# A change to a kernel

A Trainium2 kernel in raw Bass for eight cores. Each change is traced through the code before it is run; then its result is given, and at the end why.

## The inputs

From the reference program:

~~~python
D_MODEL = 1024
BATCH = 8
SEQ = 2048
DEPTH = 1
DEC_BATCH = 128
DEC_SEQ = 4
PAST_LEN = 16384
PAGE_SIZE = 128
D_MIX = D_MODEL
HEAD_DIM = 64
D_ATTN = D_MIX // 2
N_HEADS = D_ATTN // HEAD_DIM
N_KV_HEADS = 2
N_REP = N_HEADS // N_KV_HEADS
D_KV = N_KV_HEADS * HEAD_DIM
D_SSM = D_MIX - D_ATTN
SSM_GROUP = 16
N_SSM_GROUPS = D_SSM // SSM_GROUP
SSM_STATE = 64
WINDOW = 128
BLOCK = WINDOW
NUM_BUCKETS = 32
MAX_DISTANCE = 128
D_FF = 2816
D_IN = D_ATTN + 2 * D_KV + D_SSM
RMS_EPS = 1e-6
NEG_INF = -1e30
DT_MIN = 0.001
DT_MAX = 0.1
kernel_name = 'hymba_swa_sink_s5_macaron_step'
def setup_inputs(seed: int = 0) -> dict:
    key = jax.random.key(seed)
    ks = iter(jax.random.split(key, 40))
    f32 = jnp.float32
    def nrm(shape, scale):
        return jax.random.normal(next(ks), shape, f32) * scale
    w_buf = min(WINDOW, PAST_LEN)
    L, G, P, C = DEPTH, N_SSM_GROUPS, SSM_STATE, SSM_GROUP
    inp = {}
    inp['x_prompt'] = nrm((BATCH, SEQ, D_MODEL), 1.0)
    inp['x_sample'] = nrm((DEC_BATCH, DEC_SEQ, D_MODEL), 1.0)
    inp['cache_k'] = nrm((L, DEC_BATCH, w_buf, N_KV_HEADS, HEAD_DIM), 1.0)
    inp['cache_v'] = nrm((L, DEC_BATCH, w_buf, N_KV_HEADS, HEAD_DIM), 1.0)
    inp['state_ssm_re'] = nrm((L, DEC_BATCH, G, P), 0.3)
    inp['state_ssm_im'] = nrm((L, DEC_BATCH, G, P), 0.3)
    inp['rel_bias'] = nrm((NUM_BUCKETS, N_HEADS), 0.5)
    inp['ffn1_norm'] = 1.0 + nrm((L, D_MODEL), 0.01)
    inp['ffn1_w_gate'] = nrm((L, D_MODEL, D_FF), D_MODEL ** -0.5)
    inp['ffn1_w_up'] = nrm((L, D_MODEL, D_FF), D_MODEL ** -0.5)
    inp['ffn1_w_down'] = nrm((L, D_FF, D_MODEL), D_FF ** -0.5)
    inp['mix_norm'] = 1.0 + nrm((L, D_MODEL), 0.01)
    inp['w_in'] = nrm((L, D_MODEL, D_IN), D_MODEL ** -0.5)
    inp['sinks'] = nrm((L, N_HEADS), 0.5)
    inp['log_dt'] = jax.random.uniform(next(ks), (L, G), f32, math.log(DT_MIN), math.log(DT_MAX))
    inp['a_re'] = -0.5 + nrm((L, G, P), 0.01)
    inp['a_im'] = math.pi * jnp.arange(P, dtype=f32) + nrm((L, G, P), 0.01)
    inp['b_re'] = nrm((L, G, P, C), (2.0 * C) ** -0.5)
    inp['b_im'] = nrm((L, G, P, C), (2.0 * C) ** -0.5)
    inp['c_re'] = nrm((L, G, C, P), (2.0 * P) ** -0.5)
    inp['c_im'] = nrm((L, G, C, P), (2.0 * P) ** -0.5)
    inp['d_skip'] = nrm((L, D_SSM), 0.5)
    inp['w_glu'] = nrm((L, D_SSM, D_SSM), D_SSM ** -0.5)
    inp['b_glu'] = nrm((L, D_SSM), 0.01)
    inp['w_out'] = nrm((L, D_MIX, D_MODEL), D_MIX ** -0.5)
    inp['ffn2_norm'] = 1.0 + nrm((L, D_MODEL), 0.01)
    inp['ffn2_w_gate'] = nrm((L, D_MODEL, D_FF), D_MODEL ** -0.5)
    inp['ffn2_w_up'] = nrm((L, D_MODEL, D_FF), D_MODEL ** -0.5)
    inp['ffn2_w_down'] = nrm((L, D_FF, D_MODEL), D_FF ** -0.5)
    inp['final_norm'] = 1.0 + nrm((D_MODEL,), 0.01)
    return inp
~~~

## The kernel

This version passes the check below. Parts that the changes do not touch are left out, as marked.

~~~python
import contextlib
import numpy as np
import concourse.bass as bass
import concourse.mybir as mybir
from concourse.ap import AP as _AP
from concourse.bass_utils import run_bass_kernel_spmd
F32 = mybir.dt.float32
BF16 = mybir.dt.bfloat16
I32 = mybir.dt.int32
AF = mybir.ActivationFunctionType
ALU = mybir.AluOpType
NCORES = 8
D = 1024
KC = 8
DFF = 2816
NJ = 22
NJH = 11
# ... lines 18 to 22 left out
HALF = [[0, 1], [2, 3, 4]]
HBASE = [0, 1024]
HLEN = [1024, 1088]
HN = 256
NXB = 8
# ... lines 28 to 33 left out
GATE_BANK = (0, 1, 4)
UP_BANK = (2, 3, 5)
# ... lines 36 to 64 left out
    def add(self, name, step):
        sig = Sig(self.es.enter_context(self.nc.semaphore("s_" + name)), step)
        self.every.append(sig)
        return sig
    def dma(self, name):
        if name not in self.dmas:
            self.dmas[name] = self.add("d_" + name, 16)
        return self.dmas[name]
# ... lines 73 to 76 left out
    def matmul(self, *a, **k):
        return self
# ... lines 79 to 85 left out
    def wait_ge(self, sig, key):
        if self.counting:
            return
        v = sig.at[key]
        if self.upto.get(sig, 0) < v:
            self.upto[sig] = v
            self.e.wait_ge(sig.sem, v)
    def after(self, toks):
        for sig, key in toks:
            self.wait_ge(sig, key)
# ... lines 96 to 101 left out
    def pump(self, us, cap=1e9):
# ... lines 103 to 120 left out
class Mem:
# ... lines 122 to 172 left out
    def alloc(self):
# ... lines 174 to 176 left out
        self.hB = sb("hB_s", [128, KC * 1088], BF16)
# ... lines 178 to 204 left out
        self.norms = sb("norms_s", [128, 4, KC], F32)
        self.ones = sb("ones_s", [128, 128], BF16)
# ... lines 207 to 211 left out
        self.ps = [self.es.enter_context(nc.psum_tensor("ps%d" % i, [128, 512], F32))[:] for i in range(6)]
        y = self.es.enter_context(nc.psum_tensor("psy", [128, 1024], F32))
        self.att = y[:, :].rearrange("p (h d r q) -> p h d r q", h=2, d=2, r=4)
        self.ps.append(y[:, 0:512])
        self.ps.append(y[:, 512:1024])
        self.psY = y[:, :].rearrange("p (l n) -> p l n", l=4)
        self.sg = [self.sgt[:, 0:512], self.sgt[:, 512:1024]]
        self.pT = [self.sgt[:, 256 * i:256 * i + 256].bitcast(BF16) for i in range(4)]
        self.rt = [self.rtt[:, 0:512], self.rtt[:, 512:1024]]
# ... lines 221 to 224 left out
        self.ux = [m[:, 1088 * (i + 1):1088 * (i + 1) + 1024].rearrange("p (a n) -> p a n", a=4) for i in range(4)]
        self.kvbuf = self.yS[0][:, 0:1024].bitcast(F32)
        self.q = m[:, 5440:9792].rearrange("p (r t) -> p r t", r=4)
        self.kT = m[:, 9792:11904]
        self.vtok = m[:, 11904:14080].rearrange("p (b n) -> p b n", n=128)
# ... lines 230 to 235 stand in the diff
        self.wkv = k3(at[:, 2048:4096])
        self.wq = [k3(at[:, 4096:5120]), k3(at[:, 5120:6144]), k3(self.wm[:, 0:1024]), k3(self.wm[:, 1024:2048])]
        self.wglu = self.wm[:, :].rearrange("p (k n) -> p k n", k=4)
        v2 = lambda ap: ap.rearrange("p (r n) -> p r n", r=2)
        self.tab, self.Pb, self.Qb, self.Tb, self.Xb, self.gt, self.wo_own = [], [], [], [], [], [], []
        for half in range(2):
            w = self.hf[half]
            wf = w[:, 0:5120].bitcast(F32)
            self.tab.append([v2(wf[:, 0:512]), v2(wf[:, 512:1024])])
            self.Pb.append(v2(wf[:, 1024:1536]))
            self.Qb.append(v2(wf[:, 1536:2048]))
            self.Tb.append(v2(wf[:, 2048:2560]))
            self.Xb.append([v2(w[:, 5120 + 520 * i:5120 + 520 * i + 520]) for i in range(5)] + [v2(self.xbx[:, 520 * i:520 * i + 520]) for i in range(NXB - 5)])
            self.gt.append(w[:, 0:4096].bitcast(F32).rearrange("p (o n) -> p o n", o=4))
            self.wo_own.append([w[:, (7 - c) * HLEN[half]:(7 - c) * HLEN[half] + 1024] for c in range(4)])
        wB = self.hB[:, 5640:7688].bitcast(F32)
# ... lines 252 to 256 left out
        S = self.hB[:, :].bitcast(F32)
# ... lines 258 to 261 left out
        R = self.R = self.mix[:, :].bitcast(F32)
# ... lines 263 to 272 left out
        self.kc = R[:, 5984:6240].bitcast(BF16).rearrange("p (k t n) -> p k t n", k=4, t=4)
# ... lines 274 to 293 left out
    def hs(self, kc, ti):
        hf = 0 if ti < 2 else 1
        t0, n = TT[ti]
        return self.h3[hf][:, kc, t0 - HBASE[hf]:t0 - HBASE[hf] + n]
    def as_(self, jj, ti):
        hf = 0 if ti < 2 else 1
        t0, n = TT[ti]
        return self.a3[:, jj, t0 - HBASE[hf]:t0 - HBASE[hf] + n]
    def xpart(self, ap, ti, k0, nk, o=0, n=None):
        t0, nt = TT[ti]
        n = nt if n is None else n
        return ap[:, KC * t0 + k0 * nt:KC * t0 + (k0 + nk) * nt].rearrange("p (k n) -> p k n", k=nk)[:, :, o:o + n]
    def xs(self, kc, ti, o=0, n=None):
        return self.xpart(self.xT[:, :], ti, kc, 1, o, n)[:, 0, :]
    def weight(self, buf, n):
        if buf[0] == 'ring':
            return self.wf[buf[1]][:, 0:n]
        if buf[0] == 'spare':
            return self.wm[:, 0:n]
        return self.mix[:, 1408 * buf[1]:1408 * buf[1] + n]
# ... lines 314 to 316 left out
            return d["wgu%d" % (item[1] + 1)][item[2]].rearrange("p g k n -> p (g k n)"), 2048
        return d["wd%d" % (item[1] + 1)][item[2], item[3]].rearrange("p j n -> p (j n)"), NJH * 128
NORM_ST = (0, 2, 3, 5)
def xtok(S, st, kc, ti, o=0):
    if st == 0:
# ... lines 322 to 328 stand in the diff
        self.pace = pace
        self.steps = []
        self.bank = [[] for _ in range(8)]
        self.sg = [[], []]
        self.rt = [[], []]
# ... lines 334 to 338 left out
        for f, half in ((0, 0), (0, 1), (1, 0), (1, 1)):
            for h in range(2):
                self.items += [('gu', f, h * NJH + jj) for jj in range(NJH)]
# ... lines 342 to 344 left out
        self.ready = []
# ... lines 346 to 351 left out
        self.h_done = None
# ... lines 353 to 357 left out
    def add(self, *step):
        self.steps.append(step)
    def wload(self, after=()):
        if self.nxt < len(self.items):
            m, i = self.nxt, self.ring_next % 3
            self.nxt += 1
            self.ring_next += 1
            self.add('wload', m, ('ring', i), self.items[m], list(self.ring[i]) + list(after))
            self.ready.append((('ring', i), (self.S.dma('wf%d' % i), m)))
    def wload_spare(self, after):
        m = self.nxt
        self.nxt += 1
        self.add('wload', m, ('spare',), self.items[m], list(after))
        self.ready.append((('spare',), (self.S.dma('spare'), m)))
    def wload_own(self, c):
        self.add('wload', 'own%d' % c, ('mix', c), ('d', 1, 1, c), [self.mixed_end])
        self.w_own[c] = (('mix', c), (self.S.dma('wl%d' % c), 'own%d' % c))
    def wfree(self, buf, tok):
        if buf[0] == 'spare':
            self.wm = [[tok], [tok]]
            return
        self.ring[buf[1]] = [tok]
        self.wload()
    def load_x(self, ti, k0, nk, after=()):
        self.add('x', ti, k0, nk, list(after))
# ... lines 383 to 394 stand in the diff
        rb = (ti + (o > 0)) % 2
        if split:
            self.add('mp', gi, ti, bank, o, n, rb, self.bank[bank], self.rt[rb])
            self.bank[bank] = self.rt[rb] = [(S.ln, (gi, ti, o))]
            yield None
            yield None
        self.add('ms', gi, ti, bank, o, n, rb, self.bank[bank], self.rt[rb], split)
        self.bank[bank] = [(S.ln, (gi, ti, o))]
        yield None
        for kc in range(KC):
            self.add('row', gi, ti, kc, o, n, rb)
            self.rt[rb] = [(S.row, (gi, ti, kc, o))]
            yield 0.15 + 0.6 * n / 512.0
    def norm_first_b(self):
        for ti in HALF[1]:
            for kc in range(KC):
                self.square(0, kc, ti)
                yield 0.7 * TT[ti][1] / 512.0
        for i, ti in enumerate(HALF[1]):
            yield from self.norm_fin(0, ti, 6 + i % 2)
    def final_gen(self, half):
        for i, ti in enumerate(HALF[half]):
            yield None
            yield from self.final_tile(ti, 6 + i % 2, split=True)
    def final_tile(self, ti, bank, o=0, n=None, split=False):
        n = TT[ti][1] if n is None else n
        kc = 0
        for c in self.norm_fin(3, ti, bank, o, n, split):
            if c is not None:
# ... lines 424 to 427 left out
    def ffn(self, f, half, pre=None, last=False):
        S = self.S
        tiles = HALF[half]
        cnt = 0
        for h in range(2):
            order = [[(jj, ti)] for jj in range(NJH) for ti in tiles]
# ... lines 434 to 451 stand in the diff
                n = TT[ti][1]
                if sets is not None and idx < len(sets):
                    bk = sets[idx]
                else:
                    bk = [cnt % 2]
                    cnt += 1
                parts = []
                for (jj, ti), s in zip(grp, bk):
                    key = (f, half, h, jj, ti)
                    parts.append((key, s, wts[jj], self.bank[GATE_BANK[s]], self.bank[UP_BANK[s]], self.sg[s % 2]))
# ... lines 462 to 468 stand in the diff
                    if left[key[3]] == 0:
                        self.wfree(wt[0], self.h_done)
                for _ in grp:
                    yield 'g', h, 16 * n / 2400.0 + 0.04
            if h == 1:
                self.hfree[half] = [self.h_done]
# ... lines 475 to 479 left out
            nb = 4 if h == 1 or pre is not None or last else 2
            st = 1 + h + 3 * f
            for c in range(KC):
                wt = self.ready.pop(0)
                for ti in tiles:
                    self.down(f, half, h, c, ti, wt, cnt % nb)
                    cnt += 1
                    for a in pend:
                        self.square(*a)
                    pend = [(1 if f == 0 else 3, c, ti)] if h == 1 else []
                    yield 'd', h, NJH * TT[ti][1] / 2400.0 + 0.03
                self.a_done = (S.down, (st, c, tiles[-1], 0))
                self.wfree(wt[0], self.a_done)
            for a in pend:
                self.square(*a)
    def down(self, f, half, h, c, ti, wt, b, o=0, n=None):
        n = TT[ti][1] if n is None else n
        st = 1 + h + 3 * f
        key = (st, c, ti, o)
        self.add('down', key, (f, half, h), wt, b, n, self.bank[b])
        self.bank[b] = [(self.S.res, key)]
    def down_last(self):
        chunks = [self.w_own[c] if c < NOWN else self.ready.pop(0) for c in range(KC)]
        cnt = 0
        fin = None
        for k, (ti, o, n) in enumerate(((2, 0, 384), (3, 0, 384), (4, 0, 192), (4, 192, 128))):
            pend = []
            for c in range(KC):
                self.down(1, 1, 1, c, ti, chunks[c], cnt % 4, o, n)
                cnt += 1
                for a in pend:
                    self.square(*a)
                pend = [(3, c, ti, 'act', o, n)]
                if fin is not None:
                    fin.pump(NJH * n / 2400.0)
                yield 'd', 1, NJH * n / 2400.0
            for a in pend:
                self.square(*a)
            if fin is not None:
                fin.drain()
            fin = Stream(self.final_tile(ti, 4 + k % 2, o, n, k < 2), 1.0)
        fin.drain()
    def main(self):
        S = self.S
        self.add('start')
# ... lines 525 to 546 stand in the diff
            if self.slot_no < 4:
                continue
            if not setup.done:
                setup.pump(us)
            if self.tabs_on and not tabs.done:
                tp_slots += 1
                if tp_slots > 4:
                    tabs.pump(us)
            if setup.done and tabs.done:
                nrm.pump(us)
# ... lines 557 to 559 left out
        self.mixed(0, self.ffn(0, 1))
        self.mixed(1, self.ffn(1, 0))
        fin = Stream(self.final_gen(0), 0.2)
        for n, (st, h, us) in enumerate(self.ffn(1, 1, last=True)):
            self.slot_no += 1
            if n >= 4:
                fin.pump(us)
            if 68 <= n < 100 and n % 4 == 0:
                self.add('copy', (n - 68) // 4, [self.h_done])
# ... lines 569 to 571 left out
    def mixed(self, half, main):
# ... lines 573 to 580 left out
        for st, h, us in main:
            self.slot_no += 1
            if (st, h) != stage:
                if stage == ('g', 0):
                    inp.drain()
                    for _ in samp:
                        pass
# ... lines 588 to 599 left out
                stage = (st, h)
                n = 0
            n += 1
            if stage == ('g', 0):
                if n == NJH * len(HALF[1 - half]) - 5:
                    self.no_y = True
                if not inp.done:
                    if n == 10:
                        inp.drain()
                    else:
                        inp.pump(us)
# ... lines 611 to 624 left out
        S = self.S
# ... lines 626 to 639 left out
        S = self.S
# ... lines 641 to 650 left out
    def inproj(self, half):
        S = self.S
        tiles = HALF[half]
# ... lines 654 to 660 left out
        for i, ti in enumerate(tiles[:2]):
# ... lines 662 to 670 left out
        for _ in gs[0]:
# ... lines 672 to 687 left out
        for i, ti in enumerate(tiles):
# ... lines 689 to 706 left out
        for ti in tiles:
# ... lines 708 to 723 left out
    def attention(self, half):
        S = self.S
# ... lines 726 to 736 left out
        first = 8 * half
# ... lines 738 to 750 left out
        self.sg = [list(pt[0]), list(pt[1])]
# ... lines 752 to 769 left out
        S = self.S
# ... lines 771 to 858 left out
        S = self.S
# ... lines 860 to 865 left out
        self.bank[6] = self.bank[7] = [(S.gel, (half, kt))]
        self.rt = [[(S.gel, (half, kt))], [(S.gel, (half, kt))]]
    def ssm_sample(self):
        S = self.S
# ... lines 870 to 874 left out
        self.bank[6] = [(S.supd, 0)]
# ... lines 876 to 881 left out
        self.bank[7] = [(S.sgel, 3)]
        self.rt[0] = [(S.sgel, 3)]
        self.samp_live = False
    def mix_tail(self, half):
        S = self.S
        tiles = HALF[half]
# ... lines 888 to 894 left out
        for ti in tiles:
# ... lines 896 to 906 left out
        def wload(c, i):
            self.add('wo', half, c, ('wm', i), list(self.wm[i]))
            wts[c] = (('wm', i), (S.dma("wom%d" % i), (half, c)))
# ... lines 910 to 934 left out
        for i, ti in enumerate(tiles):
# ... lines 936 to 943 left out
    def sample_attention(self):
        S = self.S
# ... lines 946 to 954 left out
        self.sg = [[(S.ssv, 0)], [(S.ssv, 0)]]
        self.bank[5] = [(S.sden, 0)]
        yield None
        self.add('s_att')
        self.rt[0] = [(S.satt, 0)]
        self.bank[4] = [(S.satt, 0)]
        yield None
class Program:
# ... lines 963 to 966 left out
        self.S = Signals(self.nc, self.es)
# ... lines 968 to 992 left out
    def tensor(self, en):
        S, m, e = self.S, self.m, en.e
        ps = m.ps
        for step in self.plan.steps:
            kind, a = step[0], step[1:]
            if kind == 'mp':
                gi, ti, bank, o, n, rb, had, _ = a
                en.wait_ge(S.const, 'eps')
                en.after(had)
                for kc in range(KC):
                    g = 32 * (kc % 4)
                    en.wait_ge(*sqtok(S, gi, kc, ti, o))
                    mm = e.matmul(ps[bank][g:g + 32, :n], m.ones[:, 0:32], m.hs(kc, ti)[:, o:o + n], start=kc < 4, stop=kc >= 4,
                                  skip_group_check=True)
                mm.then_inc(*S.mp((gi, ti, o)))
            elif kind == 'ms' and a[-1]:
                gi, ti, bank, o, n, rb, _, _, _ = a
                hl = m.rt[rb].bitcast(BF16)
                en.wait_ge(S.mhi, (gi, ti, o))
                en.wait_ge(S.mlo, (gi, ti, o))
                e.matmul(ps[bank][:, :n], m.ones[:], hl[:, 0:n], start=True, stop=False)
                e.matmul(ps[bank][:, :n], m.ones[:], hl[:, 512:512 + n], start=False, stop=True).then_inc(*S.ms((gi, ti, o)))
            elif kind == 'ms':
                gi, ti, bank, o, n, rb, had, _, _ = a
                en.wait_ge(S.const, 'eps')
                en.after(had)
                for kc in range(KC):
# ... lines 1020 to 1027 stand in the diff
                for u, kc in order:
                    for key, s, (buf, t_w), g_had, u_had, _ in parts:
                        f, half, h, jj, ti = key
                        n = TT[ti][1]
                        b = UP_BANK[s] if u else GATE_BANK[s]
# ... lines 1033 to 1041 stand in the diff
                key, (f, half, h), (buf, t_w), b, n, had = a
                st, c, ti, o = key
                en.wait_ge(*t_w)
                en.after(had)
                w3 = m.weight(buf, NJH * 128).rearrange("p (j n) -> p j n", j=NJH)
                for jj in range(NJH):
                    en.wait_ge(S.prod, (f, half, h, jj, ti))
                    mm = e.matmul(ps[b][:, :n], w3[:, jj, :], m.as_(jj, ti)[:, o:o + n], start=jj == 0, stop=jj == NJH - 1)
                mm.then_inc(*S.down(key))
            elif kind == 'proj':
# ... lines 1052 to 1057 left out
                for kc in range(KC):
                    en.wait_ge(S.row, (1, ti, kc, 0))
                    mm = e.matmul(ps[b][:, :n], w[:, kc, :], m.hs(kc, ti), start=kc == 0, stop=kc == KC - 1)
                mm.then_inc(*S.proj(key))
            elif kind == 'vproj':
# ... lines 1063 to 1068 left out
                for kc in range(KC):
                    en.wait_ge(S.row, (1, BLK_TILE[blk], kc, 0))
                    mm = e.matmul(ps[b][0:n, c0:256], m.h3[half][:, kc, l0:l0 + n], m.wkv[:, kc, c0:256], start=kc == 0, stop=kc == KC - 1)
                mm.then_inc(*S.vproj(blk))
            elif kind == 'score':
# ... lines 1074 to 1098 left out
                if s == 0:
# ... lines 1100 to 1102 left out
                    for c, g in corners:
                        mm = scored(c, g, 128 * (n - 1) + 64 if c else 128 * n, c, 256)
                        if c == corners[-1][0]:
                            mm.then_inc(*S.score((n, s, g)))
                else:
                    for c, g in corners:
                        mm = scored(c, g, 128 * n + 64 * c, 1, 0)
                        if c == 1:
                            mm.then_inc(*S.score((n, s, g)))
            elif kind == 'pv':
# ... lines 1113 to 1120 left out
                for h in range(2) if n else (1,):
                    for den in range(2):
                        for g in range(2):
                            gs = slice(64 * g, 64 * g + 64)
                            mm = e.matmul(ps[6 + h][gs, 256 * den:256 * den + 256], m.ones1[:, :] if den else m.vtok[:, n - 1 + h, gs],
                                          m.pT[2 * h + g][:, 0:256], start=den == 0, stop=n == 0, skip_group_check=True)
                for den in range(2):
                    for h in range(2) if n else (0,):
                        hs = slice(64 * h, 64 * h + 64)
                        for g in range(2):
                            gs = slice(64 * g, 64 * g + 64)
                            mm = e.matmul(ps[6 + h][gs, 256 * den:256 * den + 256], m.ones1[hs, :] if den else m.vtok[hs, n - h, gs],
                                          m.pT[g][hs, 256:512], start=n == 0 and den == 0, stop=True, skip_group_check=True)
                mm.then_inc(*S.pv(n))
            elif kind == 'z':
# ... lines 1136 to 1140 left out
                for r in range(2):
                    mm = e.matmul(ps[4 + pr % 2][:, HN * r:HN * r + HN], m.BzU[:, kt, pl, r, :], m.ux[kt][:, pl, :],
                                  start=r == 0, stop=True, skip_group_check=True)
                mm.then_inc(*S.z((half, pr)))
            elif kind == 'y':
# ... lines 1146 to 1150 left out
                for l in range(4):
                    for r in range(2):
                        for pl in range(4):
                            pr = 4 * kt + pl
                            mm = e.matmul(m.psY[32 * pl:32 * pl + 32, l, :], m.CpR[:, pr, l, r, :], m.Xb[half][pr % NXB][:, r, 0:HN],
                                          start=l % 2 == 0 and r == 0, stop=False, skip_group_check=True)
                mm.then_inc(*S.y((half, kt, 'x')))
                for l in range(4):
                    for pl in range(4):
                        mm = e.matmul(m.psY[32 * pl:32 * pl + 32, l, :], m.Kin[:, kt, pl, l, :], m.ux[kt][:, pl, :],
                                      start=False, stop=True, skip_group_check=True)
                mm.then_inc(*S.y((half, kt, 'y')))
            elif kind == 's_z':
# ... lines 1164 to 1167 left out
                for kt in range(4):
                    for pl in range(4):
                        for r in range(2):
                            o = 128 * kt + 32 * pl + 16 * r
                            mm = e.matmul(ps[6][:, o:o + 16], m.BzU[:, kt, pl, r, :], m.uxs[:, kt, pl, :],
                                          start=o == 0, stop=True, skip_group_check=True)
                mm.then_inc(*S.sz(0))
            elif kind == 's_y':
# ... lines 1176 to 1186 left out
                for l in range(4):
                    for pl in range(4):
                        mm = e.matmul(ys[32 * pl:32 * pl + 32, kt, l, :], m.Kin[:, kt, pl, l, :], m.uxs[:, kt, pl, :],
                                      start=False, stop=True, skip_group_check=True)
                if kt == 3:
                    mm.then_inc(*S.sy(0))
            elif kind == 's_sc':
# ... lines 1194 to 1197 left out
                for g in range(2):
# ... lines 1199 to 1201 left out
                    for b in range(16):
                        mm = e.matmul(ps[4 + g][:, 16 * b:16 * b + 16], m.cKT[gs, b, :], m.q[gs, :, 1024 + 4 * b:1028 + 4 * b],
                                      start=False, stop=b == 15)
                    mm.then_inc(*S.ssc(('c', g)))
# ... lines 1206 to 1214 left out
            elif kind == 's_pv':
# ... lines 1216 to 1221 left out
                for g in range(2):
# ... lines 1223 to 1227 left out
                    mm = e.matmul(ps[5][gs, 0:256], m.ones1[:, :], m.pT[g][:, 0:256], start=False, stop=True)
                mm.then_inc(*S.ssv(0))
            elif kind == 'glu':
# ... lines 1231 to 1236 left out
                for oc in range(4):
                    en.after(had[oc])
                    for kt in range(4):
                        mm = e.matmul(ps[4 + oc][:, :n], m.wglu[:, kt, oc * 128:(oc + 1) * 128], m.yS[kt][:, l0:l0 + n], start=kt == 0, stop=kt == 3)
                    mm.then_inc(*S.glu((half, ti, oc)))
            elif kind == 'outp':
                key, half, (buf, t_w), b, had = a
                _, c, ti, _ = key
                l0, n = TT[ti][0] - HBASE[half], TT[ti][1]
                w = m.wo_own[half][buf[1]] if buf[0] == 'own' else m.wm[:, 1024 * buf[1]:1024 * buf[1] + 1024]
                w3 = w.rearrange("p (k n) -> p k n", k=8)
                en.wait_ge(*t_w)
# ... lines 1249 to 1254 left out
                for i in range(8):
# ... lines 1256 to 1258 left out
                    mm = e.matmul(ps[b][:, :n], w3[:, i, :], rhs, start=i == 0, stop=i == 7)
                mm.then_inc(*S.outp(key))
            elif kind == 'setup':
# ... lines 1262 to 1266 left out
                elif label in ('kin_pe0', 'kin_pe1', 'kin_pe2', 'kin_pe3'):
# ... lines 1268 to 1271 left out
                    for tau in range(4):
                        for r in range(2):
                            for pl in range(4):
                                mm = e.matmul(kp[32 * pl:32 * pl + 32, 4 * kt + tau, :], m.BLm[:, 4 * kt + pl, tau, r, :, :].rearrange("p g c -> p (g c)"),
                                              m.C0m[:, 4 * kt + pl, r, :, :].rearrange("p g c -> p (g c)"), start=r == 0, stop=r == 1)
                    mm.then_inc(*S.kin(kt))
    def scalar(self, en):
        S, m, e = self.S, self.m, en.e
        ps = m.ps
        for step in self.plan.steps:
            kind, a = step[0], step[1:]
            if kind == 'start':
                en.wait_ge(S.const, 'eps')
                e.activation(out=m.rtt[:, 0:1], in_=m.epst[:, 0:1], func=AF.Ln).then_inc(*S.warm(0))
            elif kind == 'sq':
                gi, kc, ti, eng, o, n, had = a
                if eng != 'act':
                    continue
                en.wait_ge(*xtok(S, NORM_ST[gi], kc, ti, o))
                en.after(had)
                e.activation(out=m.hs(kc, ti)[:, o:o + n], in_=m.xs(kc, ti, o, n), func=AF.Square).then_inc(*S.sqa((gi, kc, ti, o)))
            elif kind == 'mp':
                gi, ti, bank, o, n, rb, _, rt_had = a
# ... lines 1295 to 1301 stand in the diff
                if not split:
                    en.after(rt_had)
                e.activation(out=rt[:, :n], in_=ps[bank][:, :n], func=AF.Ln, bias=m.epst[:, 0:1], scale=32.0 if split else 1.0).then_inc(*S.ln((gi, ti, o)))
                en.wait_ge(S.ln, (gi, ti, o))
                e.activation(out=rt[:, :n], in_=rt[:, :n], func=AF.Exp, scale=-0.5).then_inc(*S.rstd((gi, ti, o)))
# ... lines 1307 to 1312 stand in the diff
            elif kind == 'proj':
                key, b, _ = a
                half, what, i, ti = key
                n = TT[ti][1]
                l0 = TT[ti][0] - HBASE[half]
# ... lines 1318 to 1339 left out
            elif kind == 'den':
                n, _ = a
                en.wait_ge(S.den, n)
                e.activation(out=m.rt[0], in_=m.rt[0], func=AF.Ln).then_inc(*S.lnd(n))
                en.wait_ge(S.lnd, n)
                e.activation(out=m.rt[0], in_=m.rt[0], func=AF.Exp, scale=-1.0).then_inc(*S.rden(n))
# ... lines 1346 to 1354 left out
            elif kind == 's_y':
                kt, _, rt_had = a
                if kt < 3:
                    continue
# ... lines 1359 to 1365 left out
            elif kind == 's_sc':
                _, sg_had = a
                for g in range(2):
                    en.wait_ge(S.ssc, ('c', g))
                    en.after(sg_had)
                    e.activation(out=m.pT[g][:, 0:256], in_=ps[4 + g][:, 0:256], func=AF.Exp).then_inc(*S.ssx(('c', g)))
            elif kind == 's_sn':
                _, sg_had = a
                for g in range(2):
                    en.wait_ge(S.ssc, ('n', g))
                    en.after(sg_had)
                    e.activation(out=m.pT[2 + g][0:64, 0:256].rearrange("p (b r t) -> p r b t", b=16, r=4),
                                 in_=ps[6 + g][0:64, 0:256].rearrange("p (r b t) -> p r b t", r=4, b=16), func=AF.Exp).then_inc(*S.ssx(('n', g)))
            elif kind == 's_pv':
                rt = m.rt[0]
                en.wait_ge(S.sden, 0)
                e.activation(out=rt[:, 0:256], in_=rt[:, 0:256], func=AF.Ln).then_inc(*S.slnd(0))
                en.wait_ge(S.slnd, 0)
                e.activation(out=rt[:, 0:256], in_=rt[:, 0:256], func=AF.Exp, scale=-1.0).then_inc(*S.srden(0))
            elif kind == 'glu':
                half, ti, _, g_had = a
# ... lines 1387 to 1441 left out
    def vector(self, en):
        S, m, e = self.S, self.m, en.e
        ps = m.ps
        mul, add, sub = ALU.mult, ALU.add, ALU.subtract
        setup = self.setup_dve(en)
        for step in self.plan.steps:
            kind, a = step[0], step[1:]
            if kind == 'start':
                e.memset(m.ones[:], 1.0 / D).then_inc(*S.const('ones'))
                e.memset(m.epst[:], EPS).then_inc(*S.const('eps'))
            elif kind == 'setup_dve':
                next(setup)
            elif kind == 'sq':
                gi, kc, ti, eng, o, n, had = a
                if eng != 'dve':
                    continue
                x = m.xs(kc, ti, o, n)
                en.wait_ge(*xtok(S, NORM_ST[gi], kc, ti, o))
                en.after(had)
                e.tensor_tensor(out=m.hs(kc, ti)[:, o:o + n], in0=x, in1=x, op=mul).then_inc(*S.sqd((gi, kc, ti, o)))
            elif kind == 'mp':
                gi, ti, bank, o, n, rb, _, _ = a
                hl = m.rt[rb].bitcast(BF16)
                en.wait_ge(S.mhi, (gi, ti, o))
                e.tensor_tensor(out=hl[:, 512:512 + n], in0=ps[bank][:, :n], in1=hl[:, 0:n], op=sub).then_inc(*S.mlo((gi, ti, o)))
            elif kind == 'row':
                gi, ti, kc, o, n, rb = a
                x = m.xs(kc, ti, o, n)
                en.wait_ge(S.rstd, (gi, ti, o))
                en.wait_ge(S.dma('norm'), 0)
# ... lines 1472 to 1481 stand in the diff
            elif kind == 'down':
                key, _, _, b, n, _ = a
                st, c, ti, o = key
                x = m.xs(c, ti, o, n)
                en.wait_ge(S.down, key)
                en.wait_ge(*xtok(S, st - 1, c, ti))
                e.scalar_tensor_tensor(out=x, in0=ps[b][:, :n], scalar=0.5, in1=x, op0=mul, op1=add).then_inc(*S.res(key))
            elif kind == 'outp':
# ... lines 1490 to 1492 left out
                x = m.xs(c, ti)
                en.wait_ge(S.outp, key)
                en.wait_ge(*xtok(S, 2, c, ti))
# ... lines 1496 to 1509 left out
            elif kind == 'den':
                n, rt_had = a
                rt = m.rt[0].rearrange("p (h r q) -> p h r q", h=2, r=4)
# ... lines 1513 to 1515 left out
                e.tensor_tensor(out=rt, in0=m.att[:, :, 1], in1=m.ES[:].unsqueeze(1).unsqueeze(3).to_broadcast([128, 2, 4, 64]), op=add).then_inc(*S.den(n))
            elif kind == 'att':
                half, n = a
                q0 = n * 128 - HBASE[half]
                rt = m.rt[0].rearrange("p (h r q) -> p h r q", h=2, r=4)
                en.wait_ge(S.rden, n)
                e.tensor_tensor(out=m.q[:, :, q0:q0 + 128].rearrange("p r (h q) -> p h r q", h=2), in0=m.att[:, :, 0], in1=rt, op=mul).then_inc(*S.attn(n))
# ... lines 1523 to 1647 left out
            elif kind == 's_att':
                v4 = lambda ap: ap.rearrange("p (b r t) -> p b r t", b=16, r=4)
                en.wait_ge(S.srden, 0)
                e.tensor_tensor(out=m.q[:, :, 1024:1088].rearrange("p r (b t) -> p b r t", t=4), in0=v4(ps[4][:, 0:256]),
                                in1=v4(m.rt[0][:, 0:256]), op=mul).then_inc(*S.satt(0))
# ... lines 1653 to 1659 left out
    def setup_dve(self, en):
        S, m, e = self.S, self.m, en.e
        mul, add, sub = ALU.mult, ALU.add, ALU.subtract
        at = [0]
        def done(ins, key=None):
# ... lines 1665 to 1670 left out
        def tt(o, x, y, op, key=None):
# ... lines 1672 to 1679 left out
        def stt(o, x, s, y, op0, op1, key=None):
            chained()
            done(e.scalar_tensor_tensor(out=o, in0=x, scalar=s, in1=y, op0=op0, op1=op1), key)
        def cp(o, x, key=None):
            chained()
            done(e.tensor_copy(out=o, in_=x), key)
        def fill(o, v, key=None):
            chained()
            done(e.memset(o, v), key)
        def cmul(o_r, o_i, a_r, a_i, b_r, b_i, t1, t2, c, first=None):
# ... lines 1690 to 1867 left out
        w1, w2, w3, w4 = [m.R[:, 512 + 256 * i:768 + 256 * i].rearrange("p (a c) -> p a c", a=16) for i in range(4)]
# ... lines 1869 to 1872 left out
        for tau in range(4):
# ... lines 1874 to 1879 left out
            if tau < 3:
                yield from cmul(w3, w4, bc(pm['L1r']), bc(pm['L1i']), cur_r, cur_i, w1, w2, c)
                cp(cur_r, w3)
                yield None, c
                cp(cur_i, w4)
# ... lines 1885 to 1895 left out
    def gpsimd(self, en):
        S, m, e = self.S, self.m, en.e
        d = m.dram
        for step in self.plan.steps:
            kind, a = step[0], step[1:]
            if kind == 'wload':
                key, buf, item, had = a
                src, n = m.wslice(item)
                sig = S.dma({'ring': 'wf%d', 'spare': 'spare%.0s', 'mix': 'wl%d'}[buf[0]] % buf[-1])
                en.after(had)
                e.dma_start(out=m.weight(buf, n), in_=src).then_inc(*sig(key))
# ... lines 1907 to 1933 left out
                e.memset(m.CpR[:], 0.0).then_inc(*S.clear('cpr'))
                e.memset(m.Kin[:], 0.0).then_inc(*S.clear('kin'))
                e.memset(m.C0m, 0.0).then_inc(*S.clear('c0'))
            elif kind == 'setup':
                if a[0] == 'blm_clear':
# ... lines 1939 to 1944 stand in the diff
                en.wait_ge(S.setd, 'phi')
                e.tensor_tensor(out=m.p16, in0=m.j16, in1=m.phi2[:], op=ALU.mult).then_inc(*S.phase('turn'))
            elif kind == 'phase':
                it, = a
                en.wait_ge(S.phase, 'j')
# ... lines 1950 to 1954 left out
    def sync(self, en):
        S, m, e = self.S, self.m, en.e
        d = m.dram
        outs = []
        for step in self.plan.steps:
            kind, a = step[0], step[1:]
            if kind == 'start':
                e.dma_start(out=m.norms[:], in_=d["norms"]).then_inc(*S.dma('norm')(0))
# ... lines 1963 to 2066 left out
            elif kind == 'y_out':
                ti, o, n, k0 = a
                sig = S.dma('y%d%d' % (ti, o))
                en.wait_ge(S.row, (3, ti, k0 + 1, o))
# ... lines 2071 to 2076 left out
def _layout(inputs):
    f32 = np.float32
    xp = np.asarray(inputs["x_prompt"], f32)
    xs = np.asarray(inputs["x_sample"], f32)
    shared = {}
    norms = np.stack([inputs["ffn1_norm"][0], inputs["mix_norm"][0], inputs["ffn2_norm"][0], inputs["final_norm"]], 0)
    shared["norms"] = np.ascontiguousarray(np.asarray(norms, f32).reshape(4, KC, 128).transpose(2, 0, 1))
    for f, pre in ((1, "ffn1"), (2, "ffn2")):
# ... lines 2085 to 2178 left out
~~~

## The check

Each version is built for the chip and then run in the instruction-level simulator with its race detector on. The run must end, and the outputs must be finite and agree with the reference within bounds. A version can fail by a data race, a semaphore race, a deadlock, NaN or inf, wrong values, a read of memory that it has not written, or a refusal by the build. The simulator fills memory that was never written with NaN and refuses most reads of bytes that still belong to an earlier tile.

## Change 1, to the kernel above

~~~diff
--- before.py
+++ after.py
@@ -230,6 +230,7 @@
         self.hf = [self.hA[:, :], self.hB[:, :]]
         self.h3 = [self.hA[:, :].rearrange("p (k t) -> p k t", k=KC), self.hB[:, :].rearrange("p (k t) -> p k t", k=KC)]
         self.a3 = self.aT[:, :].rearrange("p (j t) -> p j t", j=NJH)
+        self.raw = self.hB[:, 0:8192].rearrange("p (i k t) -> p i k t", i=2, k=KC)
         at = self.aT[:, 5 * 1088:5 * 1088 + 6144]
         k3 = lambda ap: ap.rearrange("p (k n) -> p k n", k=KC)
         self.wu = [k3(self.wm[:, 0:1024]), k3(self.wm[:, 1024:2048]), k3(at[:, 0:1024]), k3(at[:, 1024:2048])]
@@ -322,7 +323,7 @@
         return S.dma("x%d%d" % (ti, kc // 2 * 2 if ti == 0 else kc // 4 * 4)), 0
     return S.res, (st, kc, ti, o if st == 5 else 0)
 def sqtok(S, gi, kc, ti, o=0):
-    return (S.sqd if gi == 0 and ti < 2 and kc % 2 else S.sqa), (gi, kc, ti, o)
+    return (S.sqd if gi == 0 and ti < 2 and kc % 4 == 3 else S.sqa), (gi, kc, ti, o)
 class Plan:
     def __init__(self, S, pace):
         self.S = S
@@ -383,12 +384,54 @@
         return self.S.dma("x%d%d" % (ti, k0)), 0
     def square(self, gi, kc, ti, eng='act', o=0, n=None):
         self.add('sq', gi, kc, ti, eng, o, TT[ti][1] if n is None else n, list(self.hfree[0 if ti < 2 else 1]))
-    def squares_now(self, ti):
-        for kc in range(KC):
-            self.square(0, kc, ti, 'dve' if kc % 2 else 'act')
-    def norm_now(self, gi, ti, bank):
-        for _ in self.norm_fin(gi, ti, bank):
-            pass
+    def raw_rows(self, ti, kcs):
+        for kc in kcs:
+            self.add('raw', ti, kc)
+        for kc in kcs:
+            self.square(0, kc, ti, 'dve' if kc % 4 == 3 else 'act')
+    def norm_rows(self, ti, kcs):
+        for kc in kcs:
+            self.add('row', 0, ti, kc, 0, 512, ti)
+            self.rt[ti].append((self.S.row, (0, ti, kc, 0)))
+    def raw_pair(self, grp, sets, sums=None):
+        S = self.S
+        parts = []
+        for (jj, ti), s in zip(grp, sets):
+            key = (0, 0, 0, jj, ti)
+            parts.append((key, s, self.first_w[jj], self.bank[GATE_BANK[s]], self.bank[UP_BANK[s]], self.sg[s % 2]))
+            self.bank[GATE_BANK[s]] = [(S.prod, ('gate', key))]
+            self.bank[UP_BANK[s]] = [(S.prod, key)]
+            self.sg[s % 2] = [(S.prod, key)]
+            self.rt[ti].append((S.prod, ('up', key)))
+        if sums is None:
+            self.add('pair', parts, True, True)
+        else:
+            ti, bank = sums
+            self.add('first', parts, ti, bank, self.bank[bank])
+            self.add('ms0', 0, ti, bank, 0, 512, ti, (), (), False)
+            self.bank[bank] = [(S.ln, (0, ti, 0))]
+            self.add('pair', parts, True, False)
+        self.h_done = (S.up, parts[-1][0])
+    def first_pairs(self):
+        S = self.S
+        self.first_w = [self.ready.pop(0) for _ in range(3)]
+        for p in range(4):
+            self.raw_rows(0, (2 * p, 2 * p + 1))
+        self.raw_pair([(0, 0)], (0,), (0, 6))
+        self.norm_rows(0, range(4))
+        self.raw_pair([(1, 0)], (1,))
+        self.norm_rows(0, range(4, 8))
+        self.raw_rows(1, range(4))
+        self.raw_pair([(2, 0)], (2,))
+        self.raw_rows(1, range(4, 8))
+        self.raw_pair([(0, 1), (1, 1)], (0, 1))
+        for jj in range(2):
+            self.wfree(self.first_w[jj][0], (S.up, (0, 0, 0, jj, 1)))
+        self.add('ms', 0, 1, 7, 0, 512, 1, self.bank[7], (), False)
+        self.bank[7] = [(S.ln, (0, 1, 0))]
+        self.raw_pair([(2, 1)], (2,))
+        self.wfree(self.first_w[2][0], (S.up, (0, 0, 0, 2, 1)))
+        self.norm_rows(1, range(8))
     def norm_fin(self, gi, ti, bank, o=0, n=None, split=False):
         S = self.S
         n = TT[ti][1] if n is None else n
@@ -434,18 +477,17 @@
             sets = None
             if h == 0:
                 head = [[(0, tiles[0]), (1, tiles[0])]]
+                head += [[(jj, ti)] for ti in tiles[1:] for jj in range(2)]
+                sets = [(0, 1), (2,)]
                 if pre is None:
-                    head += [[(jj, ti)] for ti in tiles[1:] for jj in range(2)]
-                    sets = [(0, 1), (2,)]
+                    order = head + order[sum(len(g) for g in head):]
                 else:
-                    head += [[(2, 0)], [(0, 1), (1, 1)], [(2, 1)]]
-                    sets = [(0, 1), (2,), (0, 1), (2,)]
-                order = head + order[sum(len(g) for g in head):]
+                    pre()
+                    order = order[6:]
+                    sets = None
             left = {jj: len(tiles) for jj in range(NJH)}
             wts = {}
             for idx, grp in enumerate(order):
-                if pre is not None and h == 0 and idx in pre:
-                    pre[idx]()
                 for jj, ti in grp:
                     if jj not in wts:
                         wts[jj] = self.ready.pop(0)
@@ -462,7 +504,7 @@
                     self.bank[GATE_BANK[s]] = [(S.silu, key)]
                     self.bank[UP_BANK[s]] = [(S.prod, key)]
                     self.sg[s % 2] = [(S.prod, key)]
-                self.add('pair', parts)
+                self.add('pair', parts, False, True)
                 for key, s, wt, _, _, _ in parts:
                     self.h_done = (S.up, key)
                     left[key[3]] -= 1
@@ -525,22 +567,19 @@
         tx = [self.load_x(0, 2 * p, 2) for p in range(4)]
         self.wload()
         self.wload([tx[1]])
+        self.wload([tx[3]])
         for p in range(2):
-            self.load_x(1, 4 * p, 4, [tx[3], self.ready[0][1]])
-        self.wload([xtok(S, 0, 0, 1)])
-        self.wload_spare([xtok(S, 0, 4, 1)])
+            self.load_x(1, 4 * p, 4, [tx[3], self.ready[1][1]])
+        self.wload_spare([xtok(S, 0, 0, 1)])
         self.add('hold', [xtok(S, 0, 4, 1)])
         self.add('setup_in')
         sgen = self.setup_gen()
-        self.squares_now(0)
-        self.norm_now(0, 0, 6)
-        self.squares_now(1)
         xrest = [(ti, k0, 4) for ti in (2, 3, 4) for k0 in (0, 4)]
         setup = Stream(sgen, 0.75)
         tabs = Stream(self.tabs_gen(), 0.5)
         nrm = Stream(self.norm_first_b(), 0.8)
         tp_slots = 0
-        for st, h, us in self.ffn(0, 0, pre={1: lambda: self.norm_now(0, 1, 7)}):
+        for st, h, us in self.ffn(0, 0, pre=self.first_pairs):
             self.slot_no += 1
             if self.slot_no >= 40 and self.slot_no % 3 == 0 and xrest:
                 self.load_x(*xrest.pop(0), [self.h_done])
@@ -1020,8 +1059,28 @@
                     en.wait_ge(*sqtok(S, gi, kc, ti, o))
                     mm = e.matmul(ps[bank][:, :n], m.ones[:], m.hs(kc, ti)[:, o:o + n], start=kc == 0, stop=kc == KC - 1)
                 mm.then_inc(*S.ms((gi, ti, o)))
+            elif kind == 'first':
+                parts, ti, bank, had = a
+                (key, s, (buf, t_w), g_had, u_had, _), = parts
+                w4 = m.weight(buf, 2048).rearrange("p (g k n) -> p g k n", g=2, k=KC)
+                en.wait_ge(S.const, 'eps')
+                en.wait_ge(*t_w)
+                en.after(g_had)
+                en.after(u_had)
+                en.after(had)
+                for kc in range(KC):
+                    en.wait_ge(S.row, ('raw', ti, kc))
+                    for u, b in ((0, GATE_BANK[s]), (1, UP_BANK[s])):
+                        mm = e.matmul(ps[b], w4[:, u, kc, :], m.raw[:, ti, kc, :], start=kc == 0, stop=kc == KC - 1)
+                        if kc == KC - 1:
+                            mm.then_inc(*(S.up if u else S.gate)(key))
+                    en.wait_ge(*sqtok(S, 0, kc, ti))
+                    mm = e.matmul(ps[bank], m.ones[:], m.hs(kc, ti), start=kc == 0, stop=kc == KC - 1)
+                mm.then_inc(*S.ms((0, ti, 0)))
             elif kind == 'pair':
-                parts, = a
+                parts, raw, here = a
+                if not here:
+                    continue
                 order = [(0, kc) for kc in range(KC)] + [(1, kc) for kc in range(KC)]
                 if len(parts) > 1:
                     order.sort(key=lambda x: x[1])
@@ -1033,9 +1092,12 @@
                         if kc == 0:
                             en.wait_ge(*t_w)
                             en.after(u_had if u else g_had)
-                        en.wait_ge(S.row, (2 if f else 0, ti, kc, 0))
+                        if raw:
+                            en.wait_ge(S.row, ('raw', ti, kc))
+                        else:
+                            en.wait_ge(S.row, (2 if f else 0, ti, kc, 0))
                         w4 = m.weight(buf, 2048).rearrange("p (g k n) -> p g k n", g=2, k=KC)
-                        mm = e.matmul(ps[b][:, :n], w4[:, u, kc, :], m.hs(kc, ti), start=kc == 0, stop=kc == KC - 1)
+                        mm = e.matmul(ps[b][:, :n], w4[:, u, kc, :], m.raw[:, ti, kc, :] if raw else m.hs(kc, ti), start=kc == 0, stop=kc == KC - 1)
                         if kc == KC - 1:
                             mm.then_inc(*(S.up if u else S.gate)(key))
             elif kind == 'down':
@@ -1295,7 +1357,7 @@
                 en.wait_ge(S.mp, (gi, ti, o))
                 en.after(rt_had)
                 e.activation(out=m.rt[rb].bitcast(BF16)[:, 0:n], in_=ps[bank][:, :n], func=AF.Copy).then_inc(*S.mhi((gi, ti, o)))
-            elif kind == 'ms':
+            elif kind in ('ms', 'ms0'):
                 gi, ti, bank, o, n, rb, _, rt_had, split = a
                 rt = m.rt[rb]
                 en.wait_ge(S.ms, (gi, ti, o))
@@ -1307,6 +1369,10 @@
             elif kind == 'pair':
                 for key, s, _, _, _, sg_had in a[0]:
                     n = TT[key[4]][1]
+                    if a[1]:
+                        en.wait_ge(S.prod, ('gate', key))
+                        e.activation(out=m.sg[s % 2], in_=m.sg[s % 2], func=AF.Silu).then_inc(*S.silu(key))
+                        continue
                     en.wait_ge(S.gate, key)
                     en.after(sg_had)
                     e.activation(out=m.sg[s % 2][:, :n], in_=ps[GATE_BANK[s]][:, :n], func=AF.Silu).then_inc(*S.silu(key))
@@ -1472,10 +1538,26 @@
                 en.wait_ge(*xtok(S, NORM_ST[gi], kc, ti, o))
                 e.scalar_tensor_tensor(out=x if gi == 3 else m.hs(kc, ti)[:, o:o + n], in0=x, scalar=m.norms[:, gi, kc:kc + 1],
                                        in1=m.rt[rb][:, :n], op0=mul, op1=mul).then_inc(*S.row((gi, ti, kc, o)))
+            elif kind == 'raw':
+                ti, kc = a
+                en.wait_ge(S.dma('norm'), 0)
+                en.wait_ge(*xtok(S, 0, kc, ti))
+                e.tensor_scalar(out=m.raw[:, ti, kc, :], in0=m.xs(kc, ti), scalar1=m.norms[:, 0, kc:kc + 1], scalar2=None,
+                                op0=mul).then_inc(*S.row(('raw', ti, kc)))
             elif kind == 'pair':
+                for key, s, _, _, _, sg_had in a[0] if a[1] else ():
+                    ti = key[4]
+                    en.wait_ge(S.rstd, (0, ti, 0))
+                    en.wait_ge(S.gate, key)
+                    en.after(sg_had)
+                    e.tensor_tensor(out=m.sg[s % 2], in0=ps[GATE_BANK[s]], in1=m.rt[ti], op=mul).then_inc(*S.prod(('gate', key)))
+                    en.wait_ge(S.up, key)
+                    e.tensor_tensor(out=ps[UP_BANK[s]], in0=ps[UP_BANK[s]], in1=m.rt[ti], op=mul).then_inc(*S.prod(('up', key)))
                 for key, s, _, _, _, _ in a[0]:
                     jj, ti = key[3:]
                     n = TT[ti][1]
+                    if a[1]:
+                        en.wait_ge(S.prod, ('up', key))
                     en.wait_ge(S.silu, key)
                     en.wait_ge(S.up, key)
                     e.tensor_tensor(out=m.as_(jj, ti), in0=ps[UP_BANK[s]][:, :n], in1=m.sg[s % 2][:, :n], op=mul).then_inc(*S.prod(key))
@@ -1939,6 +2021,7 @@
                     en.wait_ge(S.setd, 'bz')
                     e.memset(m.BLm, 0.0).then_inc(*S.clear('blm'))
             elif kind == 'phase_first':
+                en.wait_ge(S.up, (0, 0, 0, 2, 1))
                 e.iota(m.jota, pattern=[[1, HN]], base=0, channel_multiplier=0).then_inc(*S.phase('j'))
                 e.iota(m.j16, pattern=[[0, 16]], base=HN, channel_multiplier=0).then_inc(*S.phase('h'))
                 en.wait_ge(S.phase, 'h')
~~~

### Trace

1. The diff, in order.
 - Mem: `self.raw` views `hB[:, 0:8192]` as [p, 2, 8, 512] bf16.
 - `sqtok`: DVE squares become kc 3 and 7 for tiles 0 and 1; the rest go to ACT.
 - Plan: `raw_rows`, `norm_rows`, `raw_pair` and `first_pairs` replace `squares_now` and `norm_now`. They touch banks 0-5 through `GATE_BANK`/`UP_BANK`, sums banks 6 and 7, both `sg`, both `rt`, and new keys on `S.row` and `S.prod`.
 - `ffn`: `pre()` is called once and `order[6:]` follows; `pair` steps gain two flags.
 - `main`: a third ring load is added, and the x and spare load tokens shift.
 - PE: new kind `first`; `pair` may read `raw`.
 - ACT: `ms0` joins `ms`; a raw pair runs Silu in place in `sg`.
 - DVE: new kind `raw`; raw pairs get two multiplications by `rt[ti]`.
 - GpSimd: `phase_first` waits for `S.up` at (0,0,0,2,1).

2. The raw view. Columns 0:8192 hold 2*8*512 = 8192 elements, and hB has 8*1088 = 8704, so the view fits. Each (ti, kc) slice is written by the DVE `raw` step, which signals `S.row(('raw', ti, kc))`. PE waits for that same key before it reads `m.raw[:, ti, kc, :]`. The operand is SBUF with a [P,1] fp32 scalar from `norms`, and the `norm` DMA is waited for. The read has its writer.

3. Does the square token match its producer? `raw_rows` picks 'dve' if `kc % 4 == 3`, and `sqtok` picks `S.sqd` under the same test for gi 0 and ti < 2. kc 0 gives sqa, kc 3 gives sqd, kc 7 gives sqd. They agree.

4. List shapes. `ms0` and the new `ms` carry nine fields: gi, ti, bank, o, n, rb, had, rt_had, split. ACT unpacks nine, and PE's second `ms` arm unpacks nine, with `a[-1]` False keeping it out of the split arm. PE has no arm for `ms0`, which is right because `first` emits the sums and signals `S.ms((0, ti, 0))`. `pair` carries (parts, raw, here), and the later `ffn` call passes False, True. The skipped order entries are jj 0..2 for tiles 0 and 1, six in all, which equals what `first_pairs` emits: (0,0), (1,0), (2,0), (0,1), (1,1), (2,1).

5. Tile 0, run by engine. The plan gives: raw and squares for kc 0..7; `first`; `ms0`; `pair` [(0,0)] with here False; rows 0-3.
 PE in `first` waits per kc for raw and for the square, then signals gate, up and ms.
 ACT, past its squares, reaches `ms0`: waits ms, Ln, Exp, which makes `S.rstd((0,0,0))` value 1. It then reaches the pair and waits `S.prod, ('gate', key)`.
 DVE reaches the pair, waits rstd 1, gate, writes `sg[0]`, signals ('gate', key), scales up in place, signals ('up', key), waits silu, and multiplies into `as_`. ACT's Silu follows the gate token. The ring closes because `ms0` precedes the pair in ACT's stream.

6. Do the rows of tile 0 overwrite squares still needed? Row steps write `hs(kc, 0)`, where the squares sat. They wait `S.rstd`, which follows the ms matmuls reading all eight squares. Ordered. `rt[0]` keeps its contents for (1,0) and (2,0), since the next writer in these steps uses `rt[1]`.

7. Middle trip, pairs (1,0) and (2,0). DVE needs rstd 1, already met. ACT waits prod('gate', (0,0,0,1,0)), then Silu. Between them ACT runs the tile 1 squares of kc 0-2, which wait on x loads. DVE runs `raw` for tile 1 kc 0-3 before pair (2,0). No cross wait on a later step of the other engine appears here.

8. Last trips, tile 1. The plan order in `first_pairs` is:
 `self.raw_pair([(0, 1), (1, 1)], (0, 1))`, two `wfree`, then
 `self.add('ms', 0, 1, 7, 0, 512, 1, self.bank[7], (), False)`, then
 `self.raw_pair([(2, 1)], (2,))`.
 With `sums` None, the first call adds only `('pair', parts, True, True)`. So in the step list the two-part pair stands before the `ms` of tile 1. Does any engine need the rstd of tile 1 inside that pair?

9. DVE at that pair, first part, key (0,0,0,0,1): `ti = key[4]` is 1, and `en.wait_ge(S.rstd, (0, ti, 0))` asks for (0,1,0). The ACT stream increments rstd for (0,0,0) first and (0,1,0) second, so the value asked for is 2. `upto` holds 1 from tile 0, so the wait is really emitted. Only after it does DVE write `sg[0]` and signal `S.prod(('gate', key))`.

10. ACT at the same pair: `if a[1]:` then `en.wait_ge(S.prod, ('gate', key))` for key (0,0,0,0,1), then Silu, then the same for (1,1). Its loop `for step in self.plan.steps` emits in step order, so Ln and Exp for tile 1, with `S.rstd((gi, ti, o))`, come after this pair. rstd therefore stays at 1 until ACT passes a wait that DVE fulfils only after rstd reaches 2.

11. Could another instruction supply either token? (0,1,0) on `S.rstd` comes only from the ACT `ms`/`ms0` arm for tile 1, and the single such step is the one in step 8. ('gate', key) comes only from the DVE raw loop. `en.wait_ge` is on each engine's own in-order stream, and the Trainium skill's ScalarE and VectorE queues are strict FIFO, so neither passes its wait. PE is not stuck first: it runs the pair on `raw`, then the tile 1 sums in bank 7, and signals ms; ACT never gets to read it. The cycle is closed and independent of timing.

12. Remaining places, briefly. `phase_first` waits for up (2,1), so its iotas come after every PE read of `raw`; that event cannot mislead since PE needs `u_had` of set 2, the prod of (2,0), which is met before the stall. DVE setup steps follow the pairs on the same queue. What `setup_in` writes, and where `jota` lies, are left out, so an overlap with `raw` cannot be decided. The multiplications take one PSUM input and one SBUF input, fp32, legal on VectorE. The in-place up product writes the bank DVE itself waited for through `S.up`; (0,1) and (1,1) use banks 0, 2 and 1, 3.

13. Weighing. Nothing printed shows an earlier race or an illegal operand. The certain fault is the ACT–DVE cycle at the two-part pair of tile 1: ACT waits for the gate product, DVE for an rstd that ACT would issue one step later. The forecast is that the run stops there and never ends.

Verdict before the run: it deadlocks (chance of passing: 4 in 100).

### Result

The version deadlocked.

~~~text
DeadlockException: Deadlock detected!
simulate(): machine quiescent with 5 timeline(s) still parked — deadlock:
  Core 0: DVE waits for ACT, ACT waits for DVE.
  Core 0: DVE is stuck at I-11593 (EventSemaphore, just before kernel.py:1553): s_rstd (Sem108) is 1 and must be >= 2. ACT I-10000 (Activation, kernel.py:1368) would add 1, but comes 7 instructions after I-9993, where ACT is stuck; 19 more instructions would add to it.
  Core 0: ACT is stuck at I-9993 (EventSemaphore, just before kernel.py:1374): s_prod (Sem113) is 9 and must be >= 10. DVE I-11596 (TensorTensor, kernel.py:1553) would add 1, but comes 3 instructions after I-11593, where DVE is stuck; 222 more instructions would add to it.
  Core 0: PL is stuck at I-423 (EventSemaphore, just before kernel.py:1988): s_up (Sem111) is 6 and must be >= 10. PE I-959 (Matmult, kernel.py:1100) would add 1, but comes 17 instructions after I-942, where PE is stuck; 213 more instructions would add to it.
  Core 0: SP is stuck at I-72 (EventSemaphore, just before kernel.py:2082): s_setd (Sem160) is 0 and must be >= 38. DVE I-11642 (TensorTensor, kernel.py:1755) would add 1, but comes 49 instructions after I-11593, where DVE is stuck; 218 more instructions would add to it.
  Core 0: PE is stuck at I-942 (EventSemaphore, just before kernel.py:1100): s_prod (Sem113) is 9 and must be >= 10. DVE I-11596 (TensorTensor, kernel.py:1553) would add 1, but comes 3 instructions after I-11593, where DVE is stuck; 222 more instructions would add to it.
~~~

## Trying a fix

Steps 8 to 10 found this fault. DVE I-11593 wants s_rstd 2 and has 1; ACT I-9993 wants s_prod 10 and has 9; ACT I-10000 comes too late. PE, PL and SP wait behind DVE. The repair must put tile 1's `ms` step before its first raw pair.

~~~diff
--- before.py
+++ after.py
@@ -425,9 +425,9 @@
         self.raw_pair([(2, 0)], (2,))
         self.raw_rows(1, range(4, 8))
+        self.add('ms', 0, 1, 7, 0, 512, 1, self.bank[7], (), False)
+        self.bank[7] = [(S.ln, (0, 1, 0))]
         self.raw_pair([(0, 1), (1, 1)], (0, 1))
         for jj in range(2):
             self.wfree(self.first_w[jj][0], (S.up, (0, 0, 0, jj, 1)))
-        self.add('ms', 0, 1, 7, 0, 512, 1, self.bank[7], (), False)
-        self.bank[7] = [(S.ln, (0, 1, 0))]
         self.raw_pair([(2, 1)], (2,))
         self.wfree(self.first_w[2][0], (S.up, (0, 0, 0, 2, 1)))
~~~

The squares of tile 1 precede the moved step on ACT and DVE, so PE can form the sums in bank 7 and ACT can raise rstd to 2 before its gate wait. No count changes, and `rt[1]` has no earlier user here. The open risk is a race that the stall hid: `raw` shares hB with setup buffers whose left-out writers may start before PE has read it. That keeps the chance below certainty. Chance of passing: 77 in 100.

The patched version passed the check.

The run confirms that tile 1's `ms` before the pair breaks the cycle; it was not run on a chip. "must put tile 1's `ms` step before its first raw pair" holds for ACT alone: PE reads `raw` there. The patch cures the fault but over-orders PE, whose two-part pair now follows the sums and all eight squares; a PE-only pair step before `ms` would keep that overlap. The forecast's setup writers were a guess at left-out lines.

## Why change 1 failed

Each engine emits its waits in step order, as the code's loops over `self.plan.steps` show, and ScalarE and VectorE queues are strict FIFO by the Trainium skill. A token needed inside a step therefore cannot come from a later step of an engine that the same step holds until work behind that token is done. By this rule a chip would hang too (not run). Before the change `pre={1: lambda: self.norm_now(0, 1, 7)}` put tile 1's norm before its first pair.

The trace in hindsight. The forecast was right, by the right cause. Steps 8 to 11 decided it, and they hold. The products in the message fit the pairs traced in steps 5 and 7: three tile 0 pairs with three increments each. One statement is false: step 1 says that `main` gains a third ring load, but the diff only moves the third `wload` ahead of the x loads of tile 1 and changes its token from `xtok(S, 0, 0, 1)` to `tx[3]`; the forecast does not rest on it. Step 12's claim that PE's set 2 wait is met before the stall is supported by `s_up` at 6, which includes up (2,1). Its doubt on `setup_in` and `jota` rests on left-out lines; the deadlock does not settle it, though the patched version passed the simulator's check with the race detector on.

To carry over. When a change makes one plan step serve several engines, write each engine's own wait order for that step and its neighbours, and check that any token one engine awaits inside it (here the rstd of the same tile) stands in the producer's stream before every wait that needs work behind that token. The producer may issue it in an earlier step or in the same step, as the gate product and the Silu of one pair show.
